# A change to a kernel

A Trainium2 kernel in Tile. Each change is traced through the code before it is run; then its result is given, and at the end why.

## The inputs

From the reference program:

~~~python
D_MODEL = 2048
BATCH = 1
SEQ = 256
DEPTH = 1
D_A = D_MODEL // 2
D_B = D_MODEL // 2
D_C = D_MODEL // 2
GROUP = 128
N_GROUPS_B = D_B // GROUP
CHUNK = 128
CONV_A = 3
CONV_C = 31
N_BRANCH = 3
D_FF = -(-8 * D_MODEL // (3 * 256)) * 256
LN_EPS = 1e-5
DEEPNORM_ALPHA = (2 * DEPTH) ** 0.25
DEEPNORM_BETA = (8 * DEPTH) ** -0.25
D_IN = 3 * D_A + 2 * D_B + 2 * D_C + N_BRANCH * D_MODEL
SPLITS = (D_A, 2 * D_A, 3 * D_A, 3 * D_A + D_B, 3 * D_A + 2 * D_B,
          3 * D_A + 2 * D_B + D_C, 3 * D_A + 2 * D_B + 2 * D_C)
kernel_name = "hybrid_gated_conv_sgu_conformer_deepnorm"
_first_inputs = setup_inputs
_narrow_inputs = setup_inputs
~~~

The reference program's inputs, by name, type and shape:

~~~text
x: float32 [1, 256, 2048]
ln_in_g: float32 [2048]
ln_in_b: float32 [2048]
w_in: float32 [1, 2048, 13312]
gate_bias: float32 [1, 6144]
conv_a_w: float32 [1, 3, 1024]
sg_ln_g: float32 [1, 1024]
sg_ln_b: float32 [1, 1024]
sg_w: float32 [1, 8, 128, 128]
sg_b: float32 [1, 8, 128]
cc_conv_w: float32 [1, 31, 1024]
cc_conv_b: float32 [1, 1024]
cc_ln_g: float32 [1, 1024]
cc_ln_b: float32 [1, 1024]
w_branch: float32 [1, 3, 1024, 2048]
w_out: float32 [1, 2048, 2048]
ln_mix_g: float32 [1, 2048]
ln_mix_b: float32 [1, 2048]
w_ffn_in: float32 [1, 2048, 11264]
w_ffn_out: float32 [1, 5632, 2048]
ln_ffn_g: float32 [1, 2048]
ln_ffn_b: float32 [1, 2048]
~~~

## The kernel

This version passes the check below.

~~~python
from contextlib import ExitStack
import concourse.bass as bass
import concourse.tile as tile
from concourse import bass_utils, mybir
from concourse.masks import make_identity
from concourse._compat import with_exitstack
F32 = mybir.dt.float32
F32R = mybir.dt.float32r
BF16 = mybir.dt.bfloat16
AF = mybir.ActivationFunctionType
ALU = mybir.AluOpType
P = 128
D = 2048
S = 256
NT = S // P
DA = D // 2
KC = 31
KA = 3
DFF = 5632
EPS = 1e-5
ALPHA = 2.0 ** 0.25
NW = 512
KT = 2
RAW_BUFS = 5
SPLIT_BUFS = 7
DMA_AHEAD = 6
SPLIT_AHEAD = 3
DEFER = 2
BACKGROUND = 2
WARM = 16
SKEW = 5
ACT_BLOCKS = (3, 2)
SKEW_IN = 4
SKEW_OUT = 6
FF_PARTS = ((0, 4), (4, 8), (8, 11))
S_PAIRS = 3
H_PAIRS = 2
SUMS_AT = 5
X_PAIRS = 2
LEAD = 6
OFF_AB, OFF_AC, OFF_AH = 0, DA, 2 * DA
OFF_BU, OFF_BV = 3 * DA, 4 * DA
OFF_CA, OFF_CG = 5 * DA, 6 * DA
OFF_G = 7 * DA
@with_exitstack
def trunk_kernel(ctx: ExitStack, tc: tile.TileContext, x, ln_in_g, ln_in_b, w_in, gate_bias,
                 conv_a_w, sg_ln_g, sg_ln_b, sg_w, sg_b, cc_conv_w, cc_conv_b, cc_ln_g, cc_ln_b,
                 w_branch, w_out, ln_mix_g, ln_mix_b, w_ffn_in, w_ffn_out, ln_ffn_g, ln_ffn_b, out):
    nc = tc.nc
    PSUM = bass.MemoryType.PSUM
    const = ctx.enter_context(tc.tile_pool(name="const", bufs=1))
    wp = ctx.enter_context(tc.tile_pool(name="wp", bufs=SPLIT_BUFS))
    act = ctx.enter_context(tc.tile_pool(name="act", bufs=1))
    tmp = ctx.enter_context(tc.tile_pool(name="tmp", bufs=8))
    small = ctx.enter_context(tc.tile_pool(name="small", bufs=4))
    small.tile([P, 32], F32, name="align", bufs=1)
    halves = [ctx.enter_context(tc.tile_pool(name=f"ps_half{i}", bufs=4, space=PSUM)) for i in range(2)]
    def acc_bank():
        return halves[0].tile([P, NW], F32, name="acc")
    def tp_bank():
        return blocks(halves[1].tile([P, NW], F32, name="acc"))
    x2d = x.rearrange("b s d -> (b s) d")
    out2d = out.rearrange("b s d -> (b s) d")
    def cols(j, w=NW):
        return slice(j * w, (j + 1) * w)
    def new_tmp():
        return tmp.tile([P, NW], F32, name="tmp")
    def blocks(ap):
        return ap.rearrange("p (b d) -> p b d", d=P)
    plan = []
    chunk = {}
    def add_chunk(key, src, n0, kt0, nk):
        chunk[key] = (len(plan), nk)
        for k in range(0, nk, KT):
            r0 = (kt0 + k) * P
            plan.append(src[r0:r0 + KT * P, n0:n0 + NW].rearrange("(k p) n -> p k n", p=P))
    block = {}
    fast = set()
    def add_block(key, src, n0, kt0, nk, pairs=0):
        rest = nk - 2 * pairs
        lead = min(LEAD, rest)
        steps, k = [("one", 2 * pairs + q) for q in range(lead)], 2 * pairs + lead
        for i in range(pairs):
            steps.append(("pair", i))
            upto = 2 * pairs + lead + (rest - lead) * (i + 1) // pairs
            steps.extend(("one", q) for q in range(k, upto))
            k = upto
        steps.extend(("one", q) for q in range(k, nk))
        block[key] = []
        for kind, q in steps:
            ks = (q,) if kind == "one" else (2 * q, 2 * q + 1)
            block[key].append((kind, q, len(plan)))
            if kind == "pair":
                fast.add(len(plan))
            for kk in ks:
                r0 = (kt0 + kk) * P
                plan.append(src[r0:r0 + P, n0:n0 + 2 * NW].rearrange("p (n c) -> p n c", c=NW))
    raw_t, split_t = {}, {}
    state = {"dma": 0, "split": 0}
    background = []
    def split_tile(t, n=KT):
        hi = wp.tile([P, KT, NW], F32R, name="whi")[:, 0:n, :]
        nc.scalar.copy(out=hi, in_=t)
        lo = wp.tile([P, KT, NW], F32R, name="wlo")[:, 0:n, :]
        nc.vector.tensor_tensor(out=lo, in0=t, in1=hi.bitcast(F32), op=ALU.subtract)
        return hi, lo
    def split_pair(t0, t1):
        b12, b11, b22, b21 = t0[:, 0, :], t0[:, 1, :], t1[:, 0, :], t1[:, 1, :]
        ts = wp.tile([P, 3, NW], F32, name="tsum", bufs=1)
        def add(out, a, b):
            nc.vector.tensor_tensor(out=out, in0=a, in1=b, op=ALU.add)
        add(ts[:, 0, :], b11, b12)
        add(b12, b12, b22)
        add(ts[:, 1, :], ts[:, 0, :], b22)
        second = split_tile(t1)
        add(ts[:, 2, :], ts[:, 1, :], b21)
        low = split_tile(ts[:, 0:2, :])
        first = split_tile(t0)
        last = split_tile(ts[:, 2:3, :], 1)
        def part(pair, i):
            return pair[0][:, i, :], pair[1][:, i, :]
        return {"b11": part(first, 1), "t3": part(first, 0), "b22": part(second, 0), "b21": part(second, 1),
                "t1": part(low, 0), "t2": part(low, 1), "t4": part(last, 0)}
    def split_one():
        j = state["split"]
        if j in fast:
            split_t[j] = split_pair(raw_t.pop(j), raw_t.pop(j + 1))
            state["split"] += 2
            return
        t = raw_t.pop(j)
        split_t[j] = split_tile(t)
        state["split"] += 1
    def load_one():
        j = state["dma"]
        t = wp.tile([P, KT, NW], F32, name="wraw", bufs=RAW_BUFS)
        nc.sync.dma_start(out=t, in_=plan[j])
        raw_t[j] = t
        state["dma"] += 1
    def may_split():
        j = state["split"]
        return j in raw_t and (j not in fast or j + 1 in raw_t)
    def pump(i):
        while state["dma"] < min(len(plan), i + 1 + DMA_AHEAD):
            while state["dma"] - state["split"] >= RAW_BUFS:
                split_one()
            load_one()
        while state["split"] < min(len(plan), i + 1 + SPLIT_AHEAD) and may_split():
            split_one()
        for _ in range(min(BACKGROUND, len(background))):
            background.pop(0)()
    def mm_tile(ps, xh, xl, t, k, hi, lo, kk, first, last):
        ts = cols(t, P)
        nc.tensor.matmul(ps, lhsT=xh[:, k, ts], rhs=hi[:, kk, :], start=first, stop=False)
        nc.tensor.matmul(ps, lhsT=xh[:, k, ts], rhs=lo[:, kk, :], start=False, stop=False)
        nc.tensor.matmul(ps, lhsT=xl[:, k, ts], rhs=hi[:, kk, :], start=False, stop=last)
    deferred = []
    clock = [0]
    def defer(fn, after=DEFER, banks=True):
        deferred.append((clock[0] + after, fn, banks))
    def run_deferred(held=False):
        due = [d for d in deferred if d[0] <= clock[0] and not (held and d[2])]
        deferred[:] = [d for d in deferred if d not in due]
        for d in due:
            d[1]()
    def gemm(key, xs, evac, skew=0):
        first_tile, nk = chunk[key]
        xh, xl = xs
        ps = [acc_bank() for _ in range(NT)]
        n = nk // KT
        for i in range(n + skew):
            if i < n:
                pump(first_tile + i)
            for t, ii in ((0, i), (1, i - skew)):
                if not 0 <= ii < n:
                    continue
                hi, lo = split_t[first_tile + ii]
                for kk in range(KT):
                    k = ii * KT + kk
                    mm_tile(ps[t], xh, xl, t, k, hi, lo, kk, k == 0, k == nk - 1)
                if ii == n - 1:
                    if t == NT - 1:
                        halves.reverse()
                    evac(t, ps[t])
            clock[0] += 1
            run_deferred()
        for i in range(n):
            split_t.pop(first_tile + i)
    def product(ps, a, b, first, last):
        (ah, al), (bh, bl) = a, b
        nc.tensor.matmul(ps, lhsT=ah, rhs=bh, start=first, stop=False)
        nc.tensor.matmul(ps, lhsT=ah, rhs=bl, start=False, stop=False)
        nc.tensor.matmul(ps, lhsT=al, rhs=bh, start=False, stop=last)
    def gemm_block(key, xs, evac, combos=None, with_sums=None):
        steps = block[key]
        xh, xl = xs
        pairs = sum(kind == "pair" for kind, _, _ in steps)
        outs = {at: acc_bank() for at in ((0, 0), (1, 0), (0, 1), (1, 1))}
        adds, shared, free_at = {}, None, 0
        def a_of(k, t):
            return xh[:, k, cols(t, P)], xl[:, k, cols(t, P)]
        def c_of(i, c):
            return combos[0][:, c, i, :], combos[1][:, c, i, :]
        for s_, (kind, q, tile_) in enumerate(steps):
            pump(tile_)
            b = split_t.pop(tile_)
            first, last = s_ == 0, s_ == len(steps) - 1
            if kind == "one":
                hi, lo = b
                for i, ((t, n), ps) in enumerate(outs.items()):
                    product(ps, a_of(q, t), (hi[:, n, :], lo[:, n, :]), first, last)
                    if last:
                        evac(i, t, n, ps, adds.get((t, n)))
            else:
                if q == 0:
                    shared = [halves[1].tile([P, NW], F32, name="acc") for _ in range(4)]
                p1, p5, p6, p7 = shared
                st, sp = q == 0, q == pairs - 1
                product(outs[0, 1], a_of(2 * q + 1, 0), b["b21"], first, last)
                product(outs[0, 0], c_of(q, 3), b["b22"], first, last)
                product(p5, c_of(q, 0), b["t1"], st, sp)
                product(p6, c_of(q, 1), b["t2"], st, sp)
                product(p1, a_of(2 * q, 0), b["b11"], st, sp)
                product(p7, c_of(q, 2), b["t3"], st, sp)
                product(outs[1, 1], a_of(2 * q + 1, 1), b["t4"], first, last)
                if sp:
                    c1, u, r, v, w = (new_tmp() for _ in range(5))
                    nc.scalar.copy(out=c1, in_=p1)
                    nc.vector.tensor_tensor(out=u, in0=p6, in1=c1, op=ALU.add)
                    nc.vector.tensor_tensor(out=r, in0=p5, in1=u, op=ALU.subtract)
                    nc.vector.tensor_tensor(out=v, in0=u, in1=p7, op=ALU.subtract)
                    nc.vector.tensor_tensor(out=w, in0=p7, in1=r, op=ALU.add)
                    adds = {(0, 1): c1, (1, 1): v, (0, 0): r, (1, 0): w}
                    free_at = s_ + 3
                    if with_sums is not None:
                        with_sums()
            clock[0] += 1 if kind == "one" else 2
            run_deferred(shared is not None and not 0 < free_at <= s_ and not last)
        halves.reverse()
    def transpose4(src):
        tp = tp_bank()
        for b in range(4):
            nc.tensor.transpose(out=tp[:, b, :], in_=src[:, b, :], identity=ident)
        return tp
    def split_to(dst, b0, t, src):
        h = dst[0][:, b0:b0 + 4, cols(t, P)]
        nc.scalar.copy(out=h, in_=src)
        nc.vector.tensor_tensor(out=dst[1][:, b0:b0 + 4, cols(t, P)], in0=src, in1=h.bitcast(F32),
                                op=ALU.subtract)
    def mean_rstd(stats, mv=None, rs=None):
        if mv is None:
            mv = small.tile([P, 2], F32, name="mv")
        nc.vector.bn_aggr(out=mv, in_=stats)
        if rs is None:
            rs = small.tile([P, 1], F32, name="rstd")
        nc.vector.tensor_scalar(out=mv[:, 1:2], in0=mv[:, 1:2], scalar1=EPS, scalar2=None, op0=ALU.add)
        nc.gpsimd.tensor_tensor(out=rs, in0=mv[:, 1:2], in1=mhalf, op=ALU.pow)
        return mv[:, 0:1], rs
    def stats_tile(name, n):
        return [small.tile([P, n, 6], F32, name=f"{name}{t}", bufs=1) for t in range(NT)]
    wi = w_in[0]
    BR_A, BR_B, BR_C = 0, 1, 2
    def plan_in(nm, off, j):
        add_chunk((nm, j), wi, off + j * NW, 0, 16)
    def plan_branch(n):
        for b in range(2):
            add_block(("g", n, b), wi, OFF_G + n * D + 2 * b * NW, 0, 16, X_PAIRS)
            add_block(("p", n, b), w_branch[0, n], 2 * b * NW, 0, 8)
    for j in range(2):
        plan_in("cg", OFF_CG, j)
        plan_in("ca", OFF_CA, j)
    for nm, off in (("bv", OFF_BV), ("bu", OFF_BU)):
        for j in range(2):
            plan_in(nm, off, j)
    plan_branch(BR_B)
    for nm, off in (("ac", OFF_AC), ("ah", OFF_AH), ("ab", OFF_AB)):
        add_block(nm, wi, off, 0, 16, X_PAIRS)
    plan_branch(BR_A)
    plan_branch(BR_C)
    add_block(("o", 0), w_out[0], 0, 0, 16, X_PAIRS)
    for j in (2, 3):
        add_chunk(("o", j), w_out[0], j * NW, 0, 16)
    for f0, f1 in FF_PARTS:
        for f in range(f0, f1, 2):
            if f + 1 == f1:
                add_chunk(("fg", f), w_ffn_in[0], f * NW, 0, 16)
                add_chunk(("fu", f), w_ffn_in[0], DFF + f * NW, 0, 16)
                continue
            if f == 0:
                add_chunk(("fg", 0), w_ffn_in[0], 0, 0, 16)
                add_chunk(("fg", 1), w_ffn_in[0], NW, 0, 16)
            else:
                add_block(("fg", f), w_ffn_in[0], f * NW, 0, 16, S_PAIRS)
            add_block(("fu", f), w_ffn_in[0], DFF + f * NW, 0, 16, S_PAIRS)
        nk = (f1 - f0) * 4
        add_block(("fo", f0, 0), w_ffn_out[0], 0, f0 * 4, nk, H_PAIRS)
        if f1 * NW < DFF:
            add_block(("fo", f0, 1), w_ffn_out[0], 2 * NW, f0 * 4, nk, H_PAIRS)
        else:
            for j in (2, 3):
                add_chunk(("fo", f0, j), w_ffn_out[0], j * NW, f0 * 4, nk)
    cwx = ExitStack()
    cwp = cwx.enter_context(tc.tile_pool(name="cwp", bufs=1))
    cw = cwp.tile([P, 8, KC + KA], F32, name="cw")
    xin = ExitStack()
    xpool = xin.enter_context(tc.tile_pool(name="xpool", bufs=1))
    xt = [xpool.tile([P, D], F32, name=f"x{t}") for t in range(NT)]
    def load_x(t):
        for c0, c1 in ((0, 2 * NW), (2 * NW, 3 * NW), (3 * NW, 4 * NW)):
            nc.sync.dma_start(out=xt[t][:, c0:c1], in_=x2d[cols(t, P), c0:c1])
    load_x(0)
    load_one()
    load_x(1)
    load_one()
    ln_rows = xpool.tile([32, P], F32, name="ln_rows")
    rows = xpool.tile([64, P], F32, name="rows")
    cwrows = xpool.tile([KC + KA, DA], F32, name="cwrows")
    sgw = xpool.tile([P, 8, P], F32, name="sgw")
    for r0, src in ((0, ln_in_g), (16, ln_in_b)):
        nc.scalar.dma_start(out=ln_rows[r0:r0 + 16, :], in_=src.rearrange("(r p) -> r p", p=P))
    ident = const.tile([P, P], F32, name="ident")
    make_identity(nc, ident)
    mhalf = const.tile([P, 1], F32, name="mhalf")
    nc.vector.memset(mhalf, -0.5)
    warm = const.tile([P, 1], F32, name="warm")
    nc.scalar.activation(out=warm, in_=mhalf, func=AF.Sigmoid)
    mv_in = [const.tile([P, 2], F32, name=f"mvin{t}") for t in range(NT)]
    rs_in = [const.tile([P, 1], F32, name=f"rsin{t}") for t in range(NT)]
    prm = const.tile([P, 96], F32, name="prm")
    PR_ING, PR_INB, PR_MG, PR_MB, PR_SGB, PR_CB, PR_CLG, PR_CLB = 0, 16, 32, 48, 64, 72, 80, 88
    def pcol(base, b):
        return prm[:, base + b:base + b + 1]
    zero = xpool.tile([P, NW], BF16, name="zero")
    nc.vector.memset(zero, 0.0)
    wps = acc_bank()
    for i in range(WARM):
        nc.tensor.matmul(wps, lhsT=zero[:, 0:P], rhs=zero, start=i == 0, stop=i == WARM - 1)
    tp = tp_bank()
    nc.tensor.transpose(out=tp[:, 0, 0:32], in_=ln_rows, identity=ident[0:32, 0:32])
    nc.scalar.copy(out=prm[:, 0:32], in_=tp[:, 0, 0:32])
    def norm_transposed(dst, q, t, src, mu, rs, pg, pb, out_xhat, act=2, y=None):
        nc.vector.tensor_scalar(out=out_xhat, in0=src, scalar1=mu, scalar2=rs,
                                op0=ALU.subtract, op1=ALU.mult)
        tp = transpose4(blocks(out_xhat))
        y = blocks(new_tmp()) if y is None else y
        for b in range(4):
            g, bb = pcol(pg, 4 * q + b), pcol(pb, 4 * q + b)
            if b < act:
                nc.scalar.activation(out=y[:, b, :], in_=tp[:, b, :], func=AF.Identity, scale=g, bias=bb)
            else:
                nc.vector.tensor_scalar(out=y[:, b, :], in0=tp[:, b, :], scalar1=g, scalar2=bb,
                                        op0=ALU.mult, op1=ALU.add)
        split_to(dst, 4 * q, t, y)
    def new_xt(pool):
        return (pool.tile([P, 16, S], F32R, name="th"), pool.tile([P, 16, S], F32R, name="tl"))
    def token_sums(dst, q, y0, y1, n):
        a11, a12, a21, a22 = y0[:, 0:2 * n:2, :], y0[:, 1:2 * n:2, :], y1[:, 0:2 * n:2, :], y1[:, 1:2 * n:2, :]
        xa, xb = (new_tmp().rearrange("p (c b d) -> p c b d", c=2, d=P)[:, :, 0:n, :] for _ in range(2))
        x1, x2, x3, x4 = xa[:, 0], xa[:, 1], xb[:, 0], xb[:, 1]
        for o, p_, q_, op in ((x1, a21, a22, ALU.subtract), (x2, x1, a11, ALU.subtract),
                              (x3, a21, a11, ALU.subtract), (x4, a12, x2, ALU.add)):
            nc.vector.tensor_tensor(out=o, in0=p_, in1=q_, op=op)
        for c, o in ((0, xa), (2, xb)):
            h = dst[0][:, c:c + 2, q:q + n, :]
            nc.scalar.copy(out=h, in_=o)
            nc.vector.tensor_tensor(out=dst[1][:, c:c + 2, q:q + n, :], in0=o, in1=h.bitcast(F32), op=ALU.subtract)
    xT = new_xt(act)
    def new_sums():
        return tuple(act.tile([P, 4, H_PAIRS, P], F32R, name=f"sum{i}") for i in range(2))
    xTS = new_sums()
    x_kept = [blocks(xpool.tile([P, NW], F32, name=f"xk{t}")) for t in range(NT)]
    def x_stats(t):
        st = xpool.tile([P, 4, 6], F32, name=f"st{t}")
        for q in range(4):
            nc.vector.bn_stats(out=st[:, q, :], in_=xt[t][:, cols(q)])
        return mean_rstd(st, mv_in[t], rs_in[t])
    def x_norm(t, q):
        mu, rs = x_ms[t]
        norm_transposed(xT, q, t, xt[t][:, cols(q)], mu, rs, PR_ING, PR_INB, new_tmp(), act=ACT_BLOCKS[t],
                        y=x_kept[t] if q == 0 else None)
    x_ms = [x_stats(0)]
    x_norm(0, 0)
    split_one()
    x_norm(0, 1)
    split_one()
    x_norm(0, 2)
    x_ms.append(x_stats(1))
    for t, q in ((1, 0), (0, 3), (1, 1), (1, 2), (1, 3)):
        x_norm(t, q)
    for r0, n, src in ((PR_MG, 16, ln_mix_g[0]), (PR_MB, 16, ln_mix_b[0]), (PR_CB, 8, cc_conv_b[0]),
                       (PR_CLG, 8, cc_ln_g[0]), (PR_CLB, 8, cc_ln_b[0])):
        nc.sync.dma_start(out=rows[r0 - 32:r0 - 32 + n, :], in_=src.rearrange("(r p) -> r p", p=P))
    nc.sync.dma_start(out=rows[PR_SGB - 32:PR_SGB - 24, :], in_=sg_b[0])
    nc.sync.dma_start(out=cwrows[0:KC, :], in_=cc_conv_w[0])
    nc.sync.dma_start(out=cwrows[KC:KC + KA, :], in_=conv_a_w[0])
    nc.sync.dma_start(out=sgw, in_=sg_w[0].rearrange("g t s -> t g s"))
    br = ExitStack()
    brp = None
    cc_tok, cc_stats = [], stats_tile("cst", 2)
    b_ln, wT = [], []
    def more_params():
        nonlocal brp
        tp = tp_bank()
        nc.tensor.transpose(out=tp[:, 0, 0:64], in_=rows, identity=ident[0:64, 0:64])
        nc.vector.tensor_copy(out=prm[:, 32:96], in_=tp[:, 0, 0:64])
        for b0 in range(0, 8, 2):
            tp = tp_bank()
            for b in range(2):
                nc.tensor.transpose(out=tp[:, b, 0:KC + KA], in_=cwrows[:, cols(b0 + b, P)],
                                    identity=ident[0:KC + KA, 0:KC + KA])
            nc.vector.tensor_copy(out=cw[:, b0:b0 + 2, :], in_=tp[:, 0:2, 0:KC + KA])
        nc.gpsimd.affine_select(out=sgw, in_=sgw, pattern=[[0, 8], [-1, P]], base=0, channel_multiplier=1,
                                compare_op=ALU.is_ge, fill=0.0)
        tps = [transpose4(sgw[:, b0:b0 + 4, :]) for b0 in range(0, 8, 4)]
        xin.close()
        brp = br.enter_context(tc.tile_pool(name="brp", bufs=1))
        wT.append(blocks(brp.tile([P, D], F32, name="merged0")[:, 0:DA]))
        for i, tp in enumerate(tps):
            nc.scalar.copy(out=wT[0][:, 4 * i:4 * i + 4, :], in_=tp)
        for src in (sg_ln_g, sg_ln_b):
            t_ = brp.tile([P, DA], F32, name="tok", bufs=2)
            nc.scalar.dma_start(out=t_, in_=src[0:1].broadcast_to([P, DA]))
            b_ln.append(t_)
    defer(lambda: token_sums(xTS, 0, x_kept[0], x_kept[1], X_PAIRS), SUMS_AT, False)
    defer(more_params, SUMS_AT + 1)
    def branch_c_chunk(j):
        sig, st = {}, {}
        def evac_cg(t, ps):
            sig[t] = new_tmp()
            nc.scalar.activation(out=sig[t], in_=ps, func=AF.Sigmoid)
        gemm(("cg", j), xT, evac_cg, skew=SKEW_IN if j == 0 else 0)
        def evac_ca(t, ps):
            y = new_tmp()
            nc.vector.tensor_tensor(out=y, in0=ps, in1=sig[t], op=ALU.mult)
            def later():
                if t == 0:
                    st["pad"] = brp.tile([P, 4, KC + 1 + S], F32, name="pad", bufs=2)
                    nc.vector.memset(st["pad"][:, :, 0:KC - 1], 0.0)
                tp = transpose4(blocks(y))
                nc.scalar.copy(out=st["pad"][:, :, KC - 1 + t * P:KC - 1 + (t + 1) * P], in_=tp)
                if t == NT - 1:
                    queue_conv(st["pad"])
            defer(later)
        def queue_conv(pad):
            def tap(q, b):
                if q == 0 and b == 0:
                    st["cv"] = brp.tile([P, 4, S], F32, name="cv", bufs=2)
                cv, w_ = st["cv"], cw[:, 4 * j + b, q:q + 1]
                if q == 0:
                    nc.vector.tensor_scalar(out=cv[:, b, :], in0=pad[:, b, 0:S], scalar1=w_,
                                            scalar2=pcol(PR_CB, 4 * j + b), op0=ALU.mult, op1=ALU.add)
                else:
                    nc.vector.scalar_tensor_tensor(out=cv[:, b, :], in0=pad[:, b, q:q + S], scalar=w_,
                                                   in1=cv[:, b, :], op0=ALU.mult, op1=ALU.add)
            def back():
                if not cc_tok:
                    cc_tok.extend(brp.tile([P, DA], F32, name="tok", bufs=2) for _ in range(NT))
                for t in range(NT):
                    tp = transpose4(st["cv"][:, :, cols(t, P)])
                    dst = cc_tok[t][:, cols(j)]
                    nc.scalar.copy(out=blocks(dst), in_=tp)
                    nc.vector.bn_stats(out=cc_stats[t][:, j, :], in_=dst)
            for q in range(KC):
                for b in range(4):
                    background.append(lambda q=q, b=b: tap(q, b))
            background.append(lambda: defer(back))
        gemm(("ca", j), xT, evac_ca)
    for j in range(2):
        branch_c_chunk(j)
    def finish_c(y):
        for t in range(NT):
            mu, rs = mean_rstd(cc_stats[t])
            nc.vector.tensor_scalar(out=cc_tok[t], in0=cc_tok[t], scalar1=mu, scalar2=rs,
                                    op0=ALU.subtract, op1=ALU.mult)
        for b0 in range(0, 8, 2):
            tp = tp_bank().rearrange("p (b t) d -> p b (t d)", b=2)
            for b in range(2):
                for t in range(NT):
                    nc.tensor.transpose(out=tp[:, b, cols(t, P)], in_=cc_tok[t][:, cols(b0 + b, P)],
                                        identity=ident)
            z, sg = new_tmp().rearrange("p (b s) -> p b s", b=2), new_tmp().rearrange("p (b s) -> p b s", b=2)
            for b in range(2):
                nc.vector.tensor_scalar(out=z[:, b, :], in0=tp[:, b, :], scalar1=pcol(PR_CLG, b0 + b),
                                        scalar2=pcol(PR_CLB, b0 + b), op0=ALU.mult, op1=ALU.add)
            nc.scalar.activation(out=sg, in_=z, func=AF.Sigmoid)
            nc.vector.tensor_tensor(out=z, in0=z, in1=sg, op=ALU.mult)
            h = y[0][:, b0:b0 + 2, :]
            nc.scalar.copy(out=h, in_=z)
            nc.vector.tensor_tensor(out=y[1][:, b0:b0 + 2, :], in0=z, in1=h.bitcast(F32), op=ALU.subtract)
    def new_y():
        return (brp.tile([P, 8, S], F32R, name="yh"), brp.tile([P, 8, S], F32R, name="yl"))
    vt = {(t, j): brp.tile([P, NW], F32, name="gate", bufs=4) for t in range(NT) for j in range(2)}
    bst_ = brp.tile([P, 64], F32, name="bst")
    bst = [bst_[:, 12 * t:12 * t + 12].rearrange("p (j s) -> p j s", s=6) for t in range(NT)]
    for j in range(2):
        def evac_bv(t, ps, j=j):
            nc.scalar.copy(out=vt[t, j], in_=ps)
            nc.vector.bn_stats(out=bst[t][:, j, :], in_=vt[t, j])
        gemm(("bv", j), xT, evac_bv)
    def norm_v(t, j, mu, rs):
        v = vt[t, j]
        return [lambda: nc.vector.scalar_tensor_tensor(out=v, in0=v, scalar=mu, in1=b_ln[0][:, cols(j)],
                                                       op0=ALU.subtract, op1=ALU.mult),
                lambda: nc.vector.scalar_tensor_tensor(out=v, in0=v, scalar=rs, in1=b_ln[1][:, cols(j)],
                                                       op0=ALU.mult, op1=ALU.add)]
    b_ms = [mean_rstd(bst[t]) for t in range(NT)]
    background[:0] = [f for j in range(2) for t in range(NT) for f in norm_v(t, j, *b_ms[t])]
    yb = new_y()
    for j in range(2):
        def evac_bu(t, ps, j=j):
            u = new_tmp()
            nc.scalar.copy(out=u, in_=ps)
            def later():
                mx = tp_bank()
                for b in range(4):
                    nc.tensor.matmul(mx[:, b, :], lhsT=wT[0][:, 4 * j + b, :], rhs=vt[t, j][:, cols(b, P)],
                                     start=True, stop=True)
                for b in range(4):
                    nc.vector.scalar_tensor_tensor(out=u[:, cols(b, P)], in0=mx[:, b, :],
                                                   scalar=pcol(PR_SGB, 4 * j + b), in1=u[:, cols(b, P)],
                                                   op0=ALU.add, op1=ALU.mult)
                defer(lambda: split_to(yb, 4 * j, t, transpose4(blocks(u))), 3)
            defer(later, 3 + t)
        gemm(("bu", j), xT, evac_bu)
    merged = [brp.tile([P, D], F32, name=f"merged{t}") for t in range(NT)]
    def total(ps, add):
        if add is None:
            return ps
        c = new_tmp()
        nc.vector.tensor_tensor(out=c, in0=ps, in1=add, op=ALU.add)
        return c
    def to_left(dst, sums, k, t, a, after):
        def go():
            tp = transpose4(blocks(a))
            if k > 0:
                split_to(dst, 4 * k, t, tp)
                return
            y = kept[t] = blocks(new_tmp())
            nc.scalar.copy(out=y, in_=tp)
            split_to(dst, 0, t, y)
            if t == NT - 1:
                defer(lambda: token_sums(sums, 0, kept[0], kept[1], H_PAIRS), 1, False)
        defer(go, after)
    kept = {}
    def branch(n, y, first, mT=None):
        for b in range(2):
            gates = {}
            gb = []
            def load_bias(o=n * D + 2 * b * NW):
                for i in range(2):
                    gb.append(new_tmp())
                    nc.gpsimd.dma_start(out=gb[i], in_=gate_bias[0:1, o + i * NW:o + (i + 1) * NW].broadcast_to([P, NW]))
            def evac_g(i, t, h, ps, add):
                g = gates[t, h] = brp.tile([P, NW], F32, name="gate", bufs=4)
                nc.vector.tensor_tensor(out=g, in0=total(ps, add), in1=gb[h], op=ALU.add)
                nc.scalar.activation(out=g, in_=g, func=AF.Sigmoid)
            gemm_block(("g", n, b), xT, evac_g, xTS, load_bias)
            if b == 1 and mT is not None:
                mT.extend(new_xt(act))
                mTS.extend(new_sums())
                later = late[:]
                late.clear()
                for i, f in enumerate(later):
                    f(DEFER + i)
            def evac_p(i, t, h, ps, add):
                j = 2 * b + h
                m = merged[t][:, cols(j)]
                z = gates[t, h]
                if first:
                    nc.vector.tensor_tensor(out=m, in0=ps, in1=z, op=ALU.mult)
                else:
                    nc.vector.tensor_tensor(out=z, in0=ps, in1=z, op=ALU.mult)
                    nc.vector.tensor_tensor(out=m, in0=m, in1=z, op=ALU.add)
                if mT is not None:
                    def move(after):
                        to_left(mT, mTS, j, t, m, after)
                    if b == 0:
                        late.append(move)
                    else:
                        move(DEFER + 1 + i)
            gemm_block(("p", n, b), y(), evac_p)
    late, mTS = [], []
    branch(BR_B, lambda: yb, True)
    ya = new_y()
    ac, pads, cvs = {}, {}, {}
    def evac_ac(i, t, h, ps, add):
        a = ac[t, h] = brp.tile([P, NW], F32, name="gate", bufs=4)
        if add is None:
            nc.scalar.copy(out=a, in_=ps)
        else:
            nc.vector.tensor_tensor(out=a, in0=ps, in1=add, op=ALU.add)
    gemm_block("ac", xT, evac_ac, xTS)
    def evac_ah(i, t, h, ps, add):
        u = ac[t, h]
        nc.vector.tensor_tensor(out=u, in0=total(ps, add), in1=u, op=ALU.mult)
        def later():
            if h not in pads:
                pads[h] = brp.tile([P, 4, KC + 1 + S], F32, name="pad", bufs=2)
                nc.vector.memset(pads[h][:, :, 0:KA - 1], 0.0)
            pad = pads[h]
            tp = transpose4(blocks(u))
            nc.scalar.copy(out=pad[:, :, KA - 1 + t * P:KA - 1 + (t + 1) * P], in_=tp)
            if t < NT - 1:
                return
            cv = cvs[h] = brp.tile([P, 4, S], F32, name="cv", bufs=2)
            for q in range(KA):
                for b in range(4):
                    w_ = cw[:, 4 * h + b, KC + q:KC + q + 1]
                    if q == 0:
                        nc.vector.tensor_scalar(out=cv[:, b, :], in0=pad[:, b, 0:S], scalar1=w_,
                                                scalar2=None, op0=ALU.mult)
                    else:
                        nc.vector.scalar_tensor_tensor(out=cv[:, b, :], in0=pad[:, b, q:q + S], scalar=w_,
                                                       in1=cv[:, b, :], op0=ALU.mult, op1=ALU.add)
        defer(later, DEFER + i)
    gemm_block("ah", xT, evac_ah, xTS)
    def evac_ab(i, t, h, ps, add):
        a = total(ps, add)
        if add is None:
            a = new_tmp()
            nc.scalar.copy(out=a, in_=ps)
        def later():
            tp = transpose4(blocks(a))
            z = blocks(a)
            nc.vector.tensor_tensor(out=z, in0=tp, in1=cvs[h][:, :, cols(t, P)], op=ALU.mult)
            split_to(ya, 4 * h, t, z)
        defer(later, DEFER + i)
    gemm_block("ab", xT, evac_ab, xTS)
    branch(BR_A, lambda: ya, False)
    while background:
        background.pop(0)()
    yc, mT = [], []
    def prepare_c():
        yc.extend(new_y())
        finish_c(yc)
    defer(prepare_c, 3)
    branch(BR_C, lambda: yc, False, mT)
    ffp = None
    R, x2T, xS = [], [], []
    def open_ffn():
        nonlocal ffp
        br.close()
        cwx.close()
        ffp = ctx.enter_context(tc.tile_pool(name="ffp", bufs=1))
        ffp.tile([P, 16], F32, name="align")
        x2T.extend(new_xt(ffp))
        R.extend(ffp.tile([P, D], F32, name=f"R{t}") for t in range(NT))
        xS.extend(ffp.tile([P, 4, S_PAIRS, P], F32R, name=f"xS{i}") for i in range(2))
    defer(open_ffn, 1)
    def bcast(src, j):
        t_ = new_tmp()
        nc.gpsimd.dma_start(out=t_, in_=src[0:1, cols(j)].broadcast_to([P, NW]))
        return t_
    stm = stats_tile("stm", 4)
    lg2, lb2 = (a.rearrange("(o d) -> o d", o=1) for a in (ln_in_g, ln_in_b))
    def residual_rows(j):
        for t in range(NT):
            nc.gpsimd.dma_start(out=R[t][:, cols(j)], in_=x2d[cols(t, P), cols(j)])
    def residual(j, wait):
        gj, bj = bcast(lg2, j), bcast(lb2, j)
        def go():
            for t in range(NT):
                xr = R[t][:, cols(j)]
                nc.vector.scalar_tensor_tensor(out=xr, in0=xr, scalar=mv_in[t][:, 0:1], in1=gj,
                                               op0=ALU.subtract, op1=ALU.mult)
                nc.vector.scalar_tensor_tensor(out=xr, in0=xr, scalar=rs_in[t], in1=bj,
                                               op0=ALU.mult, op1=ALU.add)
        defer(go, wait, False)
    def evac_o(t, j, ps, add=None):
        dst = R[t][:, cols(j)]
        nc.vector.scalar_tensor_tensor(out=dst, in0=dst, scalar=ALPHA, in1=total(ps, add),
                                       op0=ALU.mult, op1=ALU.add)
        nc.vector.bn_stats(out=stm[t][:, j, :], in_=dst)
        if j < 3:
            return
        mu, rs = mean_rstd(stm[t])
        for q in range(4):
            r_ = R[t][:, cols(q)]
            y = None
            if 2 * q < S_PAIRS:
                y = kept[t, q] = blocks(ffp.tile([P, NW], F32, name="a", bufs=4))
            norm_transposed(x2T, q, t, r_, mu, rs, PR_MG, PR_MB, r_, y=y)
        if t == NT - 1:
            for q in range((S_PAIRS + 1) // 2):
                defer(lambda q=q: token_sums(xS, 2 * q, kept[0, q], kept[1, q], min(2, S_PAIRS - 2 * q)), 6 + q, False)
    for j, at in enumerate((2, 4, 8, 10)):
        defer(lambda j=j: residual_rows(j), at, False)
    for j, at in enumerate((5, 7, 15, 17)):
        defer(lambda j=j: residual(j, 4), at, False)
    gemm_block(("o", 0), mT, lambda i, t, h, ps, add: evac_o(t, h, ps, add), mTS)
    for j in (2, 3):
        gemm(("o", j), mT, lambda t, ps, j=j: evac_o(t, j, ps), skew=SKEW if j == 3 else 0)
    def mix_residual(j):
        gj, bj = bcast(ln_mix_g, j), bcast(ln_mix_b, j)
        def go():
            for t in range(NT):
                cs = R[t][:, cols(j)]
                nc.vector.scalar_tensor_tensor(out=cs, in0=cs, scalar=ALPHA, in1=gj, op0=ALU.mult, op1=ALU.mult)
                nc.vector.scalar_tensor_tensor(out=cs, in0=bj, scalar=ALPHA, in1=cs, op0=ALU.mult, op1=ALU.add)
        defer(go, 3, False)
    stf = stats_tile("stm", 4)
    f_ln = {}
    def silu(ps, add=None):
        c = total(ps, add)
        a = ffp.tile([P, NW], F32, name="a", bufs=4)
        nc.scalar.activation(out=a, in_=c, func=AF.Sigmoid)
        nc.vector.tensor_tensor(out=a, in0=c, in1=a, op=ALU.mult)
        return a
    def gated(a, ps, add=None):
        nc.vector.tensor_tensor(out=a, in0=total(ps, add), in1=a, op=ALU.mult)
    def add_out(t, j, ps):
        r_ = R[t][:, cols(j)]
        nc.vector.tensor_tensor(out=r_, in0=r_, in1=ps, op=ALU.add)
        if not last_part:
            return
        nc.vector.bn_stats(out=stf[t][:, j, :], in_=r_)
        if j < 3:
            return
        mu, rs = mean_rstd(stf[t])
        for q in range(4):
            r_ = R[t][:, cols(q)]
            nc.vector.scalar_tensor_tensor(out=r_, in0=r_, scalar=mu, in1=f_ln[0, q],
                                           op0=ALU.subtract, op1=ALU.mult)
            nc.vector.scalar_tensor_tensor(out=r_, in0=r_, scalar=rs, in1=f_ln[1, q],
                                           op0=ALU.mult, op1=ALU.add)
            (nc.sync, nc.scalar)[q % 2].dma_start(out=out2d[cols(t, P), cols(q)], in_=r_)
    for f0, f1 in FF_PARTS:
        hT, hS = new_xt(act), new_sums()
        last_part = f1 * NW == DFF
        for f in range(f0, f1, 2):
            gate = {}
            if f == 0 or f + 1 == f1:
                for n in range(min(2, f1 - f)):
                    def evac_fg(t, ps, n=n):
                        gate[t, n] = silu(ps)
                    gemm(("fg", f + n), x2T, evac_fg, skew=SKEW if f + n == 0 else 0)
            else:
                def evac_fgb(i, t, n, ps, add):
                    gate[t, n] = silu(ps, add)
                gemm_block(("fg", f), x2T, evac_fgb, xS)
            if f < 4:
                for j in range(f, f + 2):
                    defer(lambda j=j: mix_residual(j), 2 + 2 * (j - f), False)
            if f + 1 == f1:
                def evac_fu(t, ps):
                    gated(gate[t, 0], ps)
                    to_left(hT, hS, f - f0, t, gate[t, 0], DEFER + t)
                gemm(("fu", f), x2T, evac_fu)
            else:
                def evac_fub(i, t, n, ps, add):
                    gated(gate[t, n], ps, add)
                    to_left(hT, hS, f + n - f0, t, gate[t, n], DEFER + 1 + i)
                gemm_block(("fu", f), x2T, evac_fub, xS)
        for b in range(2):
            if b == 1 and last_part:
                for i, src in enumerate((ln_ffn_g, ln_ffn_b)):
                    for q in range(4):
                        f_ln[i, q] = bcast(src, q)
                for j in (2, 3):
                    gemm(("fo", f0, j), hT, lambda t, ps, j=j: add_out(t, j, ps), skew=SKEW_OUT if j == 3 else 0)
            else:
                gemm_block(("fo", f0, b), hT, lambda i, t, n, ps, add, b=b: add_out(t, 2 * b + n, total(ps, add)), hS)
_INS = ["x", "ln_in_g", "ln_in_b", "w_in", "gate_bias", "conv_a_w", "sg_ln_g", "sg_ln_b", "sg_w", "sg_b",
        "cc_conv_w", "cc_conv_b", "cc_ln_g", "cc_ln_b", "w_branch", "w_out", "ln_mix_g", "ln_mix_b",
        "w_ffn_in", "w_ffn_out", "ln_ffn_g", "ln_ffn_b"]
_OUTS = [((1, 256, 2048), "float32")]
def kernel(**inputs):
    import numpy as _np
    import concourse.bacc as _bacc
    import concourse.tile as _tile
    from concourse import mybir as _mybir
    from concourse.bass_utils import run_bass_kernel_spmd as _run
    nc = _bacc.Bacc("TRN2", target_bir_lowering=False, num_devices=1)
    arrays, args = {}, []
    for name in _INS:
        a = _np.ascontiguousarray(inputs[name])
        arrays[f"in_{name}_dram"] = a
        args.append(nc.dram_tensor(f"in_{name}_dram", a.shape, _mybir.dt.from_np(a.dtype), kind="ExternalInput").ap())
    for i, (shape, dtype) in enumerate(_OUTS):
        dt = _mybir.dt.from_np(_np.dtype(dtype))
        args.append(nc.dram_tensor(f"out_{i}_dram", shape, dt, kind="ExternalOutput").ap())
    with _tile.TileContext(nc) as tc:
        trunk_kernel(tc, *args)
    r = _run(nc, [arrays], core_ids=[0])
    got = tuple(r.results[0][f"out_{i}_dram"] for i in range(len(_OUTS)))
    return got[0]
~~~

## The check

Each version is built for the chip and then run in the instruction-level simulator with its race detector on. The run must end, and the outputs must be finite and agree with the reference within bounds. A version can fail by a data race, a semaphore race, a deadlock, NaN or inf, wrong values, a read of memory that it has not written, or a refusal by the build. The simulator fills memory that was never written with NaN and refuses most reads of bytes that still belong to an earlier tile. Tile gives a tile its slot at its first write; tiles of one tag take their slots in the order in which the code first writes them, while other ready work may be reordered; a deadlock over slots is found when the kernel is built.

## Change 1, to the kernel above

~~~diff
--- before.py
+++ after.py
@@ -22,7 +22,7 @@
 NW = 512
 KT = 2
 RAW_BUFS = 5
-SPLIT_BUFS = 7
+SPLIT_BUFS = 6
 DMA_AHEAD = 6
 SPLIT_AHEAD = 3
 DEFER = 2
@@ -34,10 +34,11 @@
 SKEW_OUT = 6
 FF_PARTS = ((0, 4), (4, 8), (8, 11))
 S_PAIRS = 3
-H_PAIRS = 2
+H_PAIRS = 3
 SUMS_AT = 5
-X_PAIRS = 2
+X_PAIRS = 4
 LEAD = 6
+LEAD_G = 4
 OFF_AB, OFF_AC, OFF_AH = 0, DA, 2 * DA
 OFF_BU, OFF_BV = 3 * DA, 4 * DA
 OFF_CA, OFF_CG = 5 * DA, 6 * DA
@@ -76,9 +77,9 @@
             plan.append(src[r0:r0 + KT * P, n0:n0 + NW].rearrange("(k p) n -> p k n", p=P))
     block = {}
     fast = set()
-    def add_block(key, src, n0, kt0, nk, pairs=0):
+    def add_block(key, src, n0, kt0, nk, pairs=0, lead=LEAD):
         rest = nk - 2 * pairs
-        lead = min(LEAD, rest)
+        lead = min(lead, rest)
         steps, k = [("one", 2 * pairs + q) for q in range(lead)], 2 * pairs + lead
         for i in range(pairs):
             steps.append(("pair", i))
@@ -98,29 +99,32 @@
     raw_t, split_t = {}, {}
     state = {"dma": 0, "split": 0}
     background = []
-    def split_tile(t, n=KT):
-        hi = wp.tile([P, KT, NW], F32R, name="whi")[:, 0:n, :]
+    def split_tile(t):
+        hi = wp.tile([P, KT, NW], F32R, name="whi")
         nc.scalar.copy(out=hi, in_=t)
-        lo = wp.tile([P, KT, NW], F32R, name="wlo")[:, 0:n, :]
+        lo = wp.tile([P, KT, NW], F32R, name="wlo")
         nc.vector.tensor_tensor(out=lo, in0=t, in1=hi.bitcast(F32), op=ALU.subtract)
         return hi, lo
     def split_pair(t0, t1):
         b12, b11, b22, b21 = t0[:, 0, :], t0[:, 1, :], t1[:, 0, :], t1[:, 1, :]
-        ts = wp.tile([P, 3, NW], F32, name="tsum", bufs=1)
+        ts = wp.tile([P, NW], F32, name="tsum", bufs=1)
         def add(out, a, b):
             nc.vector.tensor_tensor(out=out, in0=a, in1=b, op=ALU.add)
-        add(ts[:, 0, :], b11, b12)
+        add(ts, b11, b12)
         add(b12, b12, b22)
-        add(ts[:, 1, :], ts[:, 0, :], b22)
         second = split_tile(t1)
-        add(ts[:, 2, :], ts[:, 1, :], b21)
-        low = split_tile(ts[:, 0:2, :])
         first = split_tile(t0)
-        last = split_tile(ts[:, 2:3, :], 1)
+        add(b22, ts, b22)
+        add(b21, b22, b21)
+        low = split_tile(t1)
+        hi = wp.tile([P, NW], F32R, name="thi", bufs=1)
+        nc.scalar.copy(out=hi, in_=ts)
+        lo = wp.tile([P, NW], F32R, name="tlo", bufs=1)
+        nc.vector.tensor_tensor(out=lo, in0=ts, in1=hi.bitcast(F32), op=ALU.subtract)
         def part(pair, i):
             return pair[0][:, i, :], pair[1][:, i, :]
         return {"b11": part(first, 1), "t3": part(first, 0), "b22": part(second, 0), "b21": part(second, 1),
-                "t1": part(low, 0), "t2": part(low, 1), "t4": part(last, 0)}
+                "t1": (hi, lo), "t2": part(low, 0), "t4": part(low, 1)}
     def split_one():
         j = state["split"]
         if j in fast:
@@ -217,11 +221,11 @@
                 st, sp = q == 0, q == pairs - 1
                 product(outs[0, 1], a_of(2 * q + 1, 0), b["b21"], first, last)
                 product(outs[0, 0], c_of(q, 3), b["b22"], first, last)
-                product(p5, c_of(q, 0), b["t1"], st, sp)
-                product(p6, c_of(q, 1), b["t2"], st, sp)
                 product(p1, a_of(2 * q, 0), b["b11"], st, sp)
                 product(p7, c_of(q, 2), b["t3"], st, sp)
+                product(p6, c_of(q, 1), b["t2"], st, sp)
                 product(outs[1, 1], a_of(2 * q + 1, 1), b["t4"], first, last)
+                product(p5, c_of(q, 0), b["t1"], st, sp)
                 if sp:
                     c1, u, r, v, w = (new_tmp() for _ in range(5))
                     nc.scalar.copy(out=c1, in_=p1)
@@ -263,7 +267,7 @@
         add_chunk((nm, j), wi, off + j * NW, 0, 16)
     def plan_branch(n):
         for b in range(2):
-            add_block(("g", n, b), wi, OFF_G + n * D + 2 * b * NW, 0, 16, X_PAIRS)
+            add_block(("g", n, b), wi, OFF_G + n * D + 2 * b * NW, 0, 16, X_PAIRS, LEAD_G if b else LEAD)
             add_block(("p", n, b), w_branch[0, n], 2 * b * NW, 0, 8)
     for j in range(2):
         plan_in("cg", OFF_CG, j)
@@ -273,7 +277,7 @@
             plan_in(nm, off, j)
     plan_branch(BR_B)
     for nm, off in (("ac", OFF_AC), ("ah", OFF_AH), ("ab", OFF_AB)):
-        add_block(nm, wi, off, 0, 16, X_PAIRS)
+        add_block(nm, wi, off, 0, 16, X_PAIRS, LEAD if nm == "ab" else LEAD_G)
     plan_branch(BR_A)
     plan_branch(BR_C)
     add_block(("o", 0), w_out[0], 0, 0, 16, X_PAIRS)
@@ -292,9 +296,10 @@
                 add_block(("fg", f), w_ffn_in[0], f * NW, 0, 16, S_PAIRS)
             add_block(("fu", f), w_ffn_in[0], DFF + f * NW, 0, 16, S_PAIRS)
         nk = (f1 - f0) * 4
-        add_block(("fo", f0, 0), w_ffn_out[0], 0, f0 * 4, nk, H_PAIRS)
+        h_pairs = min(H_PAIRS, nk // 4 - 1)
+        add_block(("fo", f0, 0), w_ffn_out[0], 0, f0 * 4, nk, h_pairs)
         if f1 * NW < DFF:
-            add_block(("fo", f0, 1), w_ffn_out[0], 2 * NW, f0 * 4, nk, H_PAIRS)
+            add_block(("fo", f0, 1), w_ffn_out[0], 2 * NW, f0 * 4, nk, h_pairs)
         else:
             for j in (2, 3):
                 add_chunk(("fo", f0, j), w_ffn_out[0], j * NW, f0 * 4, nk)
@@ -365,9 +370,9 @@
             nc.vector.tensor_tensor(out=dst[1][:, c:c + 2, q:q + n, :], in0=o, in1=h.bitcast(F32), op=ALU.subtract)
     xT = new_xt(act)
     def new_sums():
-        return tuple(act.tile([P, 4, H_PAIRS, P], F32R, name=f"sum{i}") for i in range(2))
+        return tuple(act.tile([P, 4, X_PAIRS, P], F32R, name=f"sum{i}") for i in range(2))
     xTS = new_sums()
-    x_kept = [blocks(xpool.tile([P, NW], F32, name=f"xk{t}")) for t in range(NT)]
+    x_kept = [[blocks(xpool.tile([P, NW], F32, name=f"xk{t}{q}")) for q in range(2)] for t in range(NT)]
     def x_stats(t):
         st = xpool.tile([P, 4, 6], F32, name=f"st{t}")
         for q in range(4):
@@ -376,7 +381,7 @@
     def x_norm(t, q):
         mu, rs = x_ms[t]
         norm_transposed(xT, q, t, xt[t][:, cols(q)], mu, rs, PR_ING, PR_INB, new_tmp(), act=ACT_BLOCKS[t],
-                        y=x_kept[t] if q == 0 else None)
+                        y=x_kept[t][q] if q < 2 else None)
     x_ms = [x_stats(0)]
     x_norm(0, 0)
     split_one()
@@ -420,8 +425,9 @@
             t_ = brp.tile([P, DA], F32, name="tok", bufs=2)
             nc.scalar.dma_start(out=t_, in_=src[0:1].broadcast_to([P, DA]))
             b_ln.append(t_)
-    defer(lambda: token_sums(xTS, 0, x_kept[0], x_kept[1], X_PAIRS), SUMS_AT, False)
-    defer(more_params, SUMS_AT + 1)
+    for q in range(2):
+        defer(lambda q=q: token_sums(xTS, 2 * q, x_kept[0][q], x_kept[1][q], 2), SUMS_AT + q, False)
+    defer(more_params, SUMS_AT + 2)
     def branch_c_chunk(j):
         sig, st = {}, {}
         def evac_cg(t, ps):
@@ -528,17 +534,18 @@
         c = new_tmp()
         nc.vector.tensor_tensor(out=c, in0=ps, in1=add, op=ALU.add)
         return c
-    def to_left(dst, sums, k, t, a, after):
+    def to_left(dst, sums, k, t, a, after, pairs):
+        n = min(2, pairs - 2 * k)
         def go():
             tp = transpose4(blocks(a))
-            if k > 0:
+            if n <= 0:
                 split_to(dst, 4 * k, t, tp)
                 return
-            y = kept[t] = blocks(new_tmp())
+            y = kept[k, t] = blocks(new_tmp())
             nc.scalar.copy(out=y, in_=tp)
-            split_to(dst, 0, t, y)
+            split_to(dst, 4 * k, t, y)
             if t == NT - 1:
-                defer(lambda: token_sums(sums, 0, kept[0], kept[1], H_PAIRS), 1, False)
+                defer(lambda: token_sums(sums, 2 * k, kept[k, 0], kept[k, 1], n), 1, False)
         defer(go, after)
     kept = {}
     def branch(n, y, first, mT=None):
@@ -572,7 +579,7 @@
                     nc.vector.tensor_tensor(out=m, in0=m, in1=z, op=ALU.add)
                 if mT is not None:
                     def move(after):
-                        to_left(mT, mTS, j, t, m, after)
+                        to_left(mT, mTS, j, t, m, after, X_PAIRS)
                     if b == 0:
                         late.append(move)
                     else:
@@ -726,6 +733,7 @@
     for f0, f1 in FF_PARTS:
         hT, hS = new_xt(act), new_sums()
         last_part = f1 * NW == DFF
+        h_pairs = min(H_PAIRS, f1 - f0 - 1)
         for f in range(f0, f1, 2):
             gate = {}
             if f == 0 or f + 1 == f1:
@@ -743,12 +751,12 @@
             if f + 1 == f1:
                 def evac_fu(t, ps):
                     gated(gate[t, 0], ps)
-                    to_left(hT, hS, f - f0, t, gate[t, 0], DEFER + t)
+                    to_left(hT, hS, f - f0, t, gate[t, 0], DEFER + t, h_pairs)
                 gemm(("fu", f), x2T, evac_fu)
             else:
                 def evac_fub(i, t, n, ps, add):
                     gated(gate[t, n], ps, add)
-                    to_left(hT, hS, f + n - f0, t, gate[t, n], DEFER + 1 + i)
+                    to_left(hT, hS, f + n - f0, t, gate[t, n], DEFER + 1 + i, h_pairs)
                 gemm_block(("fu", f), x2T, evac_fub, xS)
         for b in range(2):
             if b == 1 and last_part:
~~~

### Trace

**Step 1, the hunks in order.**
- Constants: `SPLIT_BUFS` 7→6 (tags `whi`, `wlo`), `H_PAIRS` 2→3, `X_PAIRS` 2→4, new `LEAD_G = 4`.
- `add_block`: the lead becomes a parameter.
- `split_tile`/`split_pair`: `tsum` shrinks to one row, new tags `thi` and `tlo` with `bufs=1`, t2 and t4 are formed in place in `t1`.
- `gemm_block`: the p5 product moves to last in a pair.
- `plan_branch`, `ac`/`ah`/`ab`: leads of 4 or 6.
- `fo`: `h_pairs` per part.
- `new_sums`: shape `[P, 4, 4, P]`. `x_kept`: four tiles.
- Two `token_sums` calls for xT, `more_params` one clock later.
- `to_left`: takes `pairs`, keeps blocks for k = 0 and k = 1.
- Callers pass `X_PAIRS` or `h_pairs`.

**Step 2, space.** Per partition, `wp` held 7·4096·2 + 6144 + 5·4096 = 83968 bytes. It now holds 6·4096·2 + 2048·3 + 20480 = 75776, which is 8192 fewer. The two `sum` tiles grow from 4096 to 8192 each, 8192 more. The net is zero. `xpool` gains 4096 bytes, but it closes before the larger `brp` opens. Space does not change the verdict.

**Step 3, does the in-place arithmetic in `split_pair` keep its values?** `add(ts, b11, b12)` gives t1, and `add(b12, b12, b22)` gives t3. Then `second = split_tile(t1)` reads the original b22 and b21, before `add(b22, ts, b22)` overwrites b22 with t1+b22 = t2 and `add(b21, b22, b21)` overwrites b21 with t2+b21 = t4. `low` then yields t2 at index 0 and t4 at index 1, which the returned dictionary names correctly. The tracked write-after-read on `t1` orders the overwrites behind the split. The values agree.

**Step 4, can the single `thi`/`tlo` slots or six `whi` slots deadlock?** With 16 rows and 4 pairs, lead 6, the steps are ones at tiles 0–5, pairs at 6 and 8, a one at 10, pairs at 11 and 13, a one at 15. At tile 5, `pump` may split while `split < 9`, so pairs 6 and 8 can both be requested: 1+3+3 = 7 `whi` tiles for 6 slots. The seventh takes the slot that tile 5 gives back, and tile 5's matmuls need only tiles written earlier. Likewise the second pair's `thi` waits for the first pair's p5, which needs nothing from the second pair. Every wait points to an earlier consumer; no cycle appears here.

**Step 5, pair order and sums indices.** Moving p5 after `outs[1, 1]` leaves each bank's own start and stop flags in place; each bank is a separate tile. `token_sums(xTS, 2 * q, ..., 2)` for q = 0, 1 fills pairs 0–3 at clocks 5 and 6, and `more_params`, which closes `xpool`, runs at clock 7. xT's sums are complete before the first gate block. In `to_left`, `n = min(2, pairs - 2 * k)` gives 2, 2, 0, −2 for four pairs and 2, 1, −1, −3 for three; each sums slice that a pair reads has a writer.

**Step 6, `tmp` pressure.** In the last branch block the kept blocks take four `tmp` tiles and `token_sums` two more, against eight slots; `evac_p` itself takes none when `add` is absent. This does not exceed the slots.

**Step 7, the shorter leads.** Deferred work that needs banks is held once a pair starts. `ac` and the second gate blocks follow blocks that queue no late transposes, apart from branch C's moves, and those are queued after the gate block. `ah` with lead 4 follows `evac_ac`, which defers nothing. `ab` keeps 6, and `evac_ah` falls due after its steps 1 to 4. These hold.

**Step 8, which k does a block with more pairs read first?** The lead is `("one", 2 * pairs + q)`. For `("o", 0)` with `X_PAIRS` = 4 the first six steps read k = 8, 9, 10, 11, 12, 13; with two pairs they read 4 to 9. The left operand is `mT` through `a_of(q, t)`, that is `xh[:, k, cols(t, P)]`. The question is whether `mT` blocks 8 to 13 are written by then.

**Step 9, who writes `mT` block 8.** `to_left(mT, mTS, j, t, m, after, X_PAIRS)` writes blocks 4j to 4j+3 for token tile t through `split_to(dst, 4 * k, t, tp)`. Block 8 belongs to j = 2, whose `evac_p` runs at the last step of `("p", BR_C, 1)` and calls `move(DEFER + 1 + i)`. With the clock at c in that step, i = 0 (t = 0, j = 2) falls due at c+3, i = 1 (t = 1, j = 2) at c+4, and j = 3 at c+5 and c+6.

The last step of the p block raises the clock to c+1. Nothing before `gemm_block(("o", 0), ...)` calls `run_deferred`. Its step 0 issues `product(ps, a_of(8, t), ...)` for both t, then the clock becomes c+2. Step 1 reads k = 9, the clock becomes c+3, and only now is the t = 0 half of blocks 8–11 written. Step 2 reads k = 10 for t = 1 before its write at c+4. Steps 4 and 5 read blocks 12 and 13; the t = 0 half of these is written after step 3, and the t = 1 half after step 4, so step 4 reads t = 1 of block 12 early too.

With two pairs, step 4 was the first to read block 8, after the writes at steps 1 and 2. The delays were not changed with the order.

**Step 10, what the early read meets.** `mT` is `new_xt(act)`, tags `th`/`tl` with `bufs=1`, so it sits in xT's old slot. The moves for j = 0 and 1 have given it the slot, so there is an allocated tile, but blocks 8–11 hold no write by `mT`; those bytes are still xT's. The trace contains the read before the write, so tracking makes the later write wait for the read, not the reverse. No reordering can repair it.

**Step 11, the feed-forward block.** With three pairs `fo` leads with k = 6, 7, 8. Step 2 reads block 8 at t = 1, and its move falls due only after step 2. The same fault comes again on `hT`, later.

**Step 12, forecast.** Space, legality, slot waits and arithmetic close. The certain fault, on every schedule, is the read of `mT` block 8 at step 0 of `("o", 0)` before `split_to` writes it; the simulator should refuse it as another tile's bytes. Wrong values would be the outcome only if that refusal did not occur.

Verdict before the run: it reads memory that it has not written, or goes out of bounds (chance of passing: 3 in 100).

### Result

The version read memory that it had not written, or went out of bounds.

~~~text
RuntimeError: Attempt to read data for sbuf tensor th_6173 (id: 1157) accessed memory that's potentially conflicting with
  - th_138 (line 359, id: 24)
~~~

## Trying a fix

Steps 9 and 10 found this. `th_6173` is `mT`'s high half, read by `("o", 0)` before `split_to` writes it; `th_138`, id 24, line 359, is `xT`'s tile in that slot. Step 11's early reads of `hT` need the same cure: land the moves first.

~~~diff
--- before.py
+++ after.py
@@ -167,4 +167,8 @@
         for d in due:
             d[1]()
+    def settle():
+        while any(d[2] for d in deferred):
+            clock[0] += 1
+            run_deferred()
     def gemm(key, xs, evac, skew=0):
         first_tile, nk = chunk[key]
@@ -642,4 +646,5 @@
     defer(prepare_c, 3)
     branch(BR_C, lambda: yc, False, mT)
+    settle()
     ffp = None
     R, x2T, xS = [], [], []
@@ -759,4 +764,5 @@
                     to_left(hT, hS, f + n - f0, t, gate[t, n], DEFER + 1 + i, h_pairs)
                 gemm_block(("fu", f), x2T, evac_fub, xS)
+        settle()
         for b in range(2):
             if b == 1 and last_part:
~~~

`settle` runs the four pending moves before `("o", 0)` and before each `fo` group (two in the last part), so every lead block has a writer earlier in the trace. The moves use four transpose banks whose `evac` reads are already traced, and no `tmp` tile, since `n` is not positive. `open_ffn` is queued afterwards. All pair counts stay. The remaining risk is a fault further on, hidden by the stopped run, such as rounding or slots. Chance of passing: 86 in 100.

The patched version passed the check.

The run confirms the order for `mT` and, with it, the rest of the change in the simulator; the patched version was not run on a chip. `settle` before `("o", 0)` is the cure, and every pair count stays. It traces the moves before the leading rows instead of among them. The `settle` before `fo` was not tested alone, and in the last part, with two pairs, it orders more than needed.

## Why change 1 failed

The deciding rule comes from the check: most reads of bytes that still belong to an earlier tile are refused, and the matmul's read of `mT` here is one of them. Tile orders accesses as the code traces them, so a write traced after the read cannot supply it.

Before the change the `move` delays were the same, but with two pairs `("o", 0)` started at k = 4 and reached k = 8 only at step 4, after both writes. By the code, a chip would multiply stale `xT` data and give wrong values (not run).

The trace in hindsight. The forecast was right. Steps 8 to 10 decided it, and the message's two `th` tiles agree with step 10.

Step 7 is false in "falls due after its steps 1 to 4". `evac_ah` queues `DEFER + i`, due at c+2 to c+5, and `ab`'s steps counted from 0 end at c+2 to c+5, so the work runs after steps 0 to 3. The lead of 6 still covers it. Step 7 also leaves out `back`, whose transposes `background` defers from inside the blocks: the last step of `("p", BR_B, 0)` queues the first one, and it falls due in the lead of the second gate block. A `back` that falls due among the pairs is held and runs by the last step of its block, so the conclusion stands.

Step 11's second fault, on `hT`, recounts correctly for the two parts with three pairs. The patched version closes it with the `settle` before `fo`; no run shows it separately.

To carry over. When a constant changes the order in which a loop reads blocks, compare the first read of each block with the clock at which its deferred write falls due, for every operand that the preceding block still fills.
